# A change to a kernel

A Trainium2 kernel in Tile. Each change is traced through the code before it is run; then its result is given, and at the end why.

## The inputs

From the reference program:

~~~python
D_MODEL = 1024
BATCH = 1
SEQ = 512
DEPTH = 1
GRID_W = 64
CTX_LEN = 256
H_RET = 4
RET_DK = 128
RET_DV = 128
RET_W = H_RET * RET_DV
H_GDN = 4
GDN_DK = 128
GDN_DV = 128
GDN_W = H_GDN * GDN_DV
SHORT_CONV = 3
CHUNK = 128
ROPE_BASE = 10000.0
N_STATE = 2 * RET_W + 2 * GDN_W + 4 * H_GDN
N_QUERY = 2 * RET_W + 2 * GDN_W + 2 * D_MODEL
N_IN = N_STATE + N_QUERY
N_EXPERTS = 64
TOP_K = 8
N_GROUPS = 8
TOPK_GROUPS = 4
D_EXPERT = 256
D_SHARED = 256
ROUTED_SCALE = 2.5
EXPERT_BLOCK = 128
EPS = 1e-6
D_MIX = D_MODEL
CONV_CH = D_MIX // 2
CONV_WIDTH = 31
N_HEADS = 8
HEAD_DIM = (D_MIX - CONV_CH) // N_HEADS
ATTN_W = N_HEADS * HEAD_DIM
NA_ROWS = 8
NA_COLS = 16
QB_W = 16
KB_W = 32
N_EXPERTS_2 = 16
D_EXPERT_2 = 2048
EC_FACTOR = 2
N_MOD = 6
NEG_INF = -1e30
W_IN_COLS = 2 * CONV_CH + 3 * ATTN_W
_drawn_inputs = setup_inputs
def setup_inputs(seed=0):
    out = dict(first_inputs(seed))
    for name, value in second_inputs(seed + 1).items():
        if name != "x":
            out[name + "_2"] = value
    return out
def setup_inputs(seed=0):
    import zlib
    import numpy as np
    out = dict(_drawn_inputs(seed))
    spreads = {}
    factors = {'norm_mix_post': 3.65,
     'norm_ffn_post': 5.486,
     'ret_gn_w': 4.362,
     'gdn_norm_w': 4.1,
     'ctx_2': 3.268,
     'b_mod_2': 4.5,
     'norm_mix_g_2': 8.0,
     'conv_b_2': 8.0,
     'conv_ln_g_2': 8.0,
     'conv_ln_b_2': 8.0,
     'rpb_2': 8.0,
     'norm_ffn_g_2': 8.0}
    for name, (base, spread) in spreads.items():
        noise = np.random.default_rng([zlib.crc32(name.encode()), seed]).standard_normal(out[name].shape)
        drawn = base * np.exp(spread * noise) if base else spread * noise
        out[name] = jnp.asarray(drawn.astype(out[name].dtype))
    for name, factor in factors.items():
        out[name] = (out[name] * factor).astype(out[name].dtype)
    return out
~~~

## The kernel

This version passes the check below. Parts that the changes do not touch are left out, as marked.

~~~python
import itertools
from contextlib import ExitStack
from types import SimpleNamespace
import numpy as np
import concourse.bass as bass
import concourse.tile as tile
from concourse import mybir
from concourse._compat import with_exitstack
F32 = mybir.dt.float32
F32R = mybir.dt.float32r
BF = mybir.dt.bfloat16
I32 = mybir.dt.int32
U32 = mybir.dt.uint32
AF = mybir.ActivationFunctionType
OP = mybir.AluOpType
AX = mybir.AxisListType
PSUM = bass.MemoryType.PSUM
DRAM = bass.MemoryType.DRAM
P = 128
D = 1024
ND = 8
NX = 512
NC_ = 256
NT = 768
EPS = 1e-6
DK = 128
RSQ_DK = DK ** -0.5
NE, FE, CAP, XB = 64, 256, 128, 96
FIRST = 4
# ... lines 30 to 35 stand in the diff
O_NM = O_POS + 8
O_LS8 = O_NM + 4 * 32
O_TOK = O_LS8 + 64
O_ROOM = O_TOK + 4
O_END = O_ROOM + 64
O_COS, O_SIN, O_DF, O_DB = 0, 4 * 64, 4 * 64 + 4 * 128, 4 * 64 + 5 * 128
def make_consts():
    p = np.arange(128)[:, None]
    f = np.arange(128)[None, :]
    sq = np.zeros((N_SQ, 128, 128), np.float32)
    sq[C_ID] = p == f
    sq[C_UI] = p <= f
    sq[C_LI] = p >= f
    sq[C_US] = p < f
    sq[C_LS] = p > f
    sq[C_ONE] = 1.0
    sq[C_IOTA] = f + 0 * p
    tok = np.arange(NX)
    inv = (10000.0 ** (-np.arange(32, dtype=np.float32) / np.float32(32))).astype(np.float32)
    ang = np.concatenate([(tok // 64).astype(np.float32)[:, None] * inv,
                          (tok % 64).astype(np.float32)[:, None] * inv], axis=-1)
    cos = np.cos(ang).astype(np.float32).reshape(4, 128, 64).transpose(1, 0, 2).reshape(128, 256)
    sin = np.sin(ang).astype(np.float32)
    sin = np.concatenate([-sin, sin], axis=-1).reshape(4, 128, 128).transpose(1, 0, 2).reshape(128, 512)
# ... lines 60 to 67 left out
    pos[:, 6] = [NE - e + (FIRST - e) * 2 ** 17 if e < FIRST else NE - e for e in range(128)]
    room = np.broadcast_to(np.array(ROOM, np.float32), (128, NE))
    nm = np.zeros((128, 4, 32), np.float32)
    for n in range(4):
        b0 = min(max(16 * n - 8, 0), 32)
        for q in range(128):
# ... lines 74 to 76 left out
            for w in range(32):
                kc = b0 + w
                nm[q, n, w] = 0.0 if c0 <= kc < c0 + 16 else -1e30
    ls8 = np.broadcast_to(np.tril(np.ones((8, 8), np.float32), -1).reshape(1, 64), (128, 64))
    tok = i[:, None] + 128.0 * np.arange(4, dtype=np.float32)[None]
    kept = np.concatenate([sq.transpose(1, 0, 2).reshape(128, N_SQ * 128), pos, nm.reshape(128, 128), ls8, tok, room], axis=1)
    first = np.concatenate([cos, sin, np.maximum(f - p, 0), np.maximum(p - f, 0)], axis=1)
    return kept.astype(np.float32), first.astype(np.float32)
R_C, R_CC, R_GMIX, R_GFFN, R_CONV, R_RGN, R_GGN = 0, 8, 16, 24, 32, 68, 72
R_C2, R_CC2, R_GMIX2, R_GFFN2, R_CB2, R_LNG, R_LNB = 76, 84, 92, 100, 108, 112, 116
# ... lines 87 to 95 stand in the diff
    for _ in steps:
        for _ in range(n):
            yield
class K:
    def __init__(self, ctx, tc, a, out, dbg, stop):
        self.ctx, self.tc, self.a, self.out, self.dbg, self.stop = ctx, tc, a, out, dbg or {}, stop
        self.nc = tc.nc
        self.cp = ctx.enter_context(tc.tile_pool(name="cp", bufs=1))
        self.wp = ctx.enter_context(tc.tile_pool(name="wp", bufs=NW))
        self.up = ctx.enter_context(tc.tile_pool(name="up", bufs=1))
        self.pp = ctx.enter_context(tc.tile_pool(name="pp", bufs=8, space=PSUM))
        self.dp = ctx.enter_context(tc.tile_pool(name="dp", bufs=1, space=DRAM))
# ... lines 108 to 121 left out
    def ps(self, *shape):
        t = self.pp.tile([P, 512], F32, tag="b", name=self.nm("ps"))
        if not shape:
            return t
        return self.shaped(t[:, :int(np.prod(shape))], shape)
    def u(self, *shape, dt=F32, parts=P, name="u"):
        n = int(np.prod(shape))
        words = (n + 1) // 2 if dt == BF else n
        for tag, size, bufs in CLASSES:
            if words <= size:
                break
        else:
            raise ValueError(shape)
        t = self.up.tile([P, size * (2 if dt == BF else 1)], dt, tag=tag, bufs=bufs, name=self.nm(name))
        return self.shaped(t[:parts, :n], shape)
# ... lines 137 to 144 left out
    def wcols(self, name, c0, n):
        return self.wload(self.a[name][:, c0:c0 + n].rearrange("(k p) f -> p k f", p=P))
    def dump(self, name, ap, *idx):
        if name in self.dbg:
            d = self.dbg[name]
            self.nc.sync.dma_start(d[idx] if idx else d, ap)
    def rsqrt(self, x, n, name="rs"):
        nc = self.nc
        y, si, t = self.u(n, name=name), self.u(n, dt=I32, name="rqi"), self.u(n, name="rqu")
        nc.vector.tensor_scalar(si, x.bitcast(I32), 1, None, op0=OP.logical_shift_right)
        nc.vector.tensor_scalar(y.bitcast(I32), si, -1.0, float(0x5F3759DF), op0=OP.mult, op1=OP.add)
        nc.vector.tensor_mul(t, y, y)
        nc.vector.scalar_tensor_tensor(t, t, -0.5, x, op0=OP.mult, op1=OP.mult)
        nc.vector.scalar_tensor_tensor(y, t, 1.5, y, op0=OP.add, op1=OP.mult)
        nc.vector.tensor_mul(t, y, y)
        nc.vector.tensor_mul(t, t, x)
        c = self.u(n, name="rqc")
        nc.vector.tensor_scalar(c, t, 0.375, -1.25, op0=OP.mult, op1=OP.add)
        nc.vector.tensor_mul(c, c, t)
        nc.vector.scalar_tensor_tensor(y, c, 1.875, y, op0=OP.add, op1=OP.mult)
        return y
# ... lines 166 to 171 left out
    def three(l, r):
        n = range(len(l))
        return [(l[k][i], r[k][j]) for i, j in ((0, 0), (1, 0), (0, 1)) for k in n]
    def acc_mm(self, ps, pairs):
        n = len(pairs)
        for i, (l, r) in enumerate(pairs):
            self.nc.tensor.matmul(ps, l, r, start=(i == 0), stop=(i == n - 1))
    def transposes(self, ps, srcs, parts=P):
        for i, s in enumerate(srcs):
            self.nc.tensor.transpose(ps[:, i], s, self.ident[:parts, :parts])
    def start(self, *gens):
        self.chains += gens
    def wait(self, us):
        end = self.clock + us
        while self.clock < end:
            yield
    def tick(self):
        self.clock += 0.2
        for g in list(self.chains):
            if next(g, self) is self:
                self.chains.remove(g)
    def drain(self):
        while self.chains:
            self.tick()
    def dense(self, ps, pairs, every=2):
        n = len(pairs)
        for i, (l, r) in enumerate(pairs):
            self.nc.tensor.matmul(ps, l, r, start=(i == 0), stop=(i == n - 1))
            cols = max(int(np.prod(r.shape[1:])), 128) / 2400
            self.clock += cols if r.dtype == F32R else 4 * cols
            if i % every == every - 1:
                self.tick()
# ... lines 204 to 210 left out
    def setup(self):
# ... lines 212 to 215 left out
        self.cst = cp.tile([P, O_ROOM], F32, name="cst")
        nc.scalar.dma_start(self.cst, a["consts"][:, :O_ROOM])
        self.sq = lambda i: self.cst[:, i * 128:(i + 1) * 128]
        self.ident, self.ones = self.sq(C_ID), self.sq(C_ONE)
        self.pos = self.cst[:, O_POS:O_NM]
        pt = self.ps(2, P)
# ... lines 222 to 227 left out
        self.lg, self.alog, self.dtb = bc[:, 0:8], bc[:, 8:16], bc[:, 16:24]
# ... lines 229 to 234 left out
        nc.scalar.activation(e, src, AF.Exp, scale=-1.0)
# ... lines 236 to 240 left out
    def mod_part(self, w, b, cm, mcol, bk, pause):
        nc = self.nc
        brow, ps = self.u(512, name="brow"), self.ps()
        load = lambda k: self.wload(self.a[w][k * P:(k + 1) * P, bk * 2048:(bk + 1) * 2048])
        nxt = load(0)
        for k in range(ND):
            wt, nxt = nxt, load(k + 1) if k + 1 < ND else None
# ... lines 248 to 255 left out
        pt = self.ps(4, P)
# ... lines 257 to 274 left out
    def rms_stats(self, tiles):
        nc, n = self.nc, len(tiles)
        ss = self.u(n, name="ss")
        for t, x in enumerate(tiles):
            junk = self.u(D, name="junk")
# ... lines 280 to 282 left out
    def mod_cols(self, gcol, mcol, which_sc, r, tag):
        A = self.cp.tile([P, ND], F32, name="A" + tag)
# ... lines 285 to 287 left out
    def normed_T(self, tiles, A, B, name, perm=False):
        return self.feat_T(self.normed(tiles), A, B, name, perm)
    def normed(self, tiles):
        nc = self.nc
        rs = self.rms_stats(tiles)
# ... lines 293 to 326 left out
    def phase_a(self):
# ... lines 328 to 340 left out
        for i, _ in enumerate(self.mod_part("w_mod", 0, cm, mcol, 0, 3)):
# ... lines 342 to 347 left out
        self.drain()
# ... lines 349 to 360 left out
        gs = [SimpleNamespace(p=p, k=0, v=0, q=0, z=[]) for p in range(2)]
# ... lines 362 to 367 left out
        rs = [SimpleNamespace(p=p, z=[]) for p in range(2)]
# ... lines 369 to 387 left out
        tiles = [(2048, "a")]
# ... lines 389 to 403 left out
    def w_split(self, n, wait):
        for _ in range(wait):
# ... lines 406 to 417 left out
        for _ in self.w_split(n, 0):
# ... lines 419 to 424 left out
        ps = self.ps()[:, :n]
# ... lines 426 to 428 left out
        ps = self.ps()[:, :n]
# ... lines 430 to 442 left out
        pt = self.ps(6, 16)
# ... lines 444 to 447 left out
        be, la, g, gl, eg, egl, et, neg = [new(n) for n in ("be", "la", "g", "gl", "eg", "egl", "et", "neg")]
# ... lines 449 to 451 left out
        nc.vector.tensor_scalar(be, be, 1.0, None, op0=OP.add)
# ... lines 453 to 503 left out
        for ps, n in parts:
# ... lines 505 to 511 left out
        for t, (_, n) in zip(ts, parts):
# ... lines 513 to 521 left out
    def to_rows(self, ts, dsts, scale=1.0):
# ... lines 523 to 529 left out
        for pt, d in zip(pts, dsts):
            self.nc.scalar.activation(d, pt, AF.Copy, scale=scale)
    def unit_rows(self, dsts, scale):
        nc = self.nc
        ss = self.u(8, name="l2ss")
# ... lines 535 to 541 left out
        ss = ss[:, :c]
        nc.vector.tensor_scalar(ss, ss, 4.0 * EPS, None, op0=OP.add)
        rs = self.rsqrt(ss, c)
# ... lines 545 to 559 left out
        for pt, d in zip(pts, dsts):
# ... lines 561 to 651 left out
    def gdn_chain(self, g):
# ... lines 653 to 662 left out
        ss = self.u(8, name="oss")
# ... lines 664 to 667 left out
        rs = self.rsqrt(ss, 8)
# ... lines 669 to 671 left out
    def gdn_scan(self, g):
# ... lines 673 to 684 left out
        for step in range(6):
# ... lines 686 to 701 left out
            for i, (d, h) in enumerate(ch):
                n = n_(d)
                R = g.Rx[d][:, 4 * h + n] if n < 4 else g.Rc[d][:, 2 * h + n - 4]
# ... lines 705 to 769 left out
        ps = self.feat3(self.w_next()[0], self.hx, NX)
        t = self.u(NX, name="gsp")
        nc.scalar.activation(t, ps, AF.Tanh, scale=0.5)
        nc.gpsimd.dma_start(self.gsp[2 * dt_ + br], t)
    def gdn_inverse(self, g):
# ... lines 775 to 786 left out
        for _ in range(3):
# ... lines 788 to 803 left out
        def part(Ls, nI, d, b0, out):
            L = Ls[d]
            bs = slice(b0, b0 + nI)
            R, X = self.u(nI, P, name="R"), self.u(nI, 64, name="X")
# ... lines 808 to 876 left out
        live = []
# ... lines 878 to 915 left out
    def ret_feats(self, r):
# ... lines 917 to 922 left out
        for what, ts in (("k", 6), ("v", 6), ("q", 4)):
            w = self.w_next()
            for t in range(ts):
# ... lines 926 to 930 left out
                if what == "v" or t >= 4:
                    X, C = (r.Vx, r.Vc) if what == "v" else (r.Kx, r.Kc)
# ... lines 933 to 935 left out
    def ret_chain(self, r):
# ... lines 937 to 942 left out
        for h in range(2):
# ... lines 944 to 948 left out
            cur = [None, None]
# ... lines 950 to 997 left out
        st, mv, ve = self.u(8, 6, name="bst"), self.u(8, 2, name="bmv"), self.u(8, name="bve")
# ... lines 999 to 1004 left out
        rs = self.rsqrt(ve, 8)
# ... lines 1006 to 1010 left out
    def mix_out(self):
        nc = self.nc
        mT, parts = [self.u(2, NX, name="mT") for _ in range(4)], []
        raw = [[self.wrows(n, 256 * i, 2) for i in range(2)] for n in ("w_gdn_out", "w_ret_out")]
        for br in (1, 0):
# ... lines 1016 to 1019 left out
            ws, ys = [], []
# ... lines 1021 to 1041 left out
    def mix_rows(self):
# ... lines 1043 to 1048 left out
        A = self.mod_cols(self.col[:, R_GFFN:R_GFFN + 8], mcol, 4, 0, "f1")
        rows, self.Af = [G], A
        for cols, n in ((A, "Ar"), (mcol[:, 24:32, 0], "Br")):
            rows.append(self.bcast_row(cols, n))
            self.tick()
        return rows
    def square_split(self, raw, hf, wait):
        if hf == 0:
            self.wsq = [[], []]
        for w in raw:
            for _ in range(wait):
                yield
            hi, lo = self.split(w[:, :, hf * 512:hf * 512 + 512], (2, 512), self.nc.gpsimd, "wq")
            self.wsq[hf] += [(hi[:, j], lo[:, j]) for j in range(2)]
    def square_mm(self, x, raw, step):
        for hf in range(2):
            while len(self.wsq[hf]) < ND:
                self.tick()
            if hf == 0:
                self.start(self.square_split(raw, 1, 2))
            for t in range(4):
                ps = self.ps()
                self.dense(ps, self.three([[v[:, t * P:(t + 1) * P] for v in x[k]] for k in range(ND)], self.wsq[hf]), 6)
                step(t, hf, ps)
    def phase_b(self):
        nc, a, cp, mcol, mT = self.nc, self.a, self.cp, self.mcol, self.mT
        self.h2d = self.dp.tile([NX, D], F32, name="h2d")
        self.acc = self.dp.tile([NX, D], F32, name="acc")
        self.x1 = [self.u(D, name="xr") for _ in range(4)]
        for t in range(4):
# ... lines 1079 to 1148 stand in the diff
        wkv = [self.wcols("w_in_2", 1536 + 256 * i, 256) for i in range(2)]
        self.overflow()
        wkv += [self.wcols("w_in_2", 1536 + 256 * i, 256) for i in (2, 3)]
        ys = [self.u(D, name="moe") for _ in range(4)]
        for t in range(4):
            nc.sync.dma_start(ys[t], self.acc[t * P:(t + 1) * P])
            self.dump("moe1", ys[t], slice(t * P, t * P + P))
        self.x2 = self.x1
# ... lines 1157 to 1168 left out
        self.drain()
    def to_mixer(self, ys, G):
        nc, mcol = self.nc, self.mcol2
        st = []
        for p in range(2):
            ss = self.u(2, name="ss")
# ... lines 1175 to 1177 left out
        for p in range(2):
            nc.vector.tensor_scalar(st[p], st[p], 1.0 / D, EPS, op0=OP.mult, op1=OP.add)
            rs, ss = self.rsqrt(st[p], 2), self.u(2, name="ss")
            for i in range(2):
                y, x = ys[2 * p + i], self.x2[2 * p + i]
                nc.vector.scalar_tensor_tensor(y, y, rs[:, i:i + 1], G, op0=OP.mult, op1=OP.mult)
                (nc.vector if i else nc.gpsimd).tensor_add(x, x, y)
                self.dump("x2", x, slice((2 * p + i) * P, (2 * p + i) * P + P))
                nc.scalar.activation(self.u(D, name="junk"), x, AF.Square, accum_out=ss[:, i:i + 1])
            st[p] = ss
            yield
        for p in range(2):
            nc.vector.tensor_scalar(st[p], st[p], 1.0 / D, EPS, op0=OP.mult, op1=OP.add)
            rs = self.rsqrt(st[p], 2)
            for i in range(2):
                t = 2 * p + i
                if i:
                    nc.scalar.activation(ys[t], self.x2[t], AF.Copy, scale=rs[:, i:i + 1])
                else:
                    nc.vector.tensor_scalar(ys[t], self.x2[t], rs[:, i:i + 1], None, op0=OP.mult)
            yield
        while not self.kv_done:
            yield
        B, self.hp = mcol[:, 0:8, 0], []
        for k in range(ND):
            if k % 2 == 0:
                hi, lo = [self.u(2, NX, dt=F32R, name="hp" + c) for c in "hl"]
            pt, raw = self.ps(4, P), self.u(NX, name="hpr")
            self.transposes(pt, [x[:, k * P:(k + 1) * P] for x in ys])
            turned = lambda v: v.rearrange("p (m r c) -> p r m c", m=8, c=8)
            src = pt.rearrange("p t f -> p (t f)").rearrange("p (r m c) -> p r m c", m=8, c=8)
            nc.scalar.activation(turned(hi[:, k % 2]), src, AF.Identity, scale=self.A2x[:, k:k + 1], bias=B[:, k:k + 1])
# ... lines 1210 to 1216 stand in the diff
        v = self.u(1, name="fv")
        nc.vector.tensor_add(v, ss[:, 0:1], ss[:, 1:2])
        nc.vector.tensor_scalar(v, v, 1.0 / D, EPS, op0=OP.mult, op1=OP.add)
        rs = self.rsqrt(v, 1)
        for hf in range(2):
            h = slice(hf * 512, hf * 512 + 512)
# ... lines 1223 to 1230 stand in the diff
            if i == 0:
# ... lines 1232 to 1263 stand in the diff
        ss = self.u(n, name="ss")
        for t, x in enumerate(tiles):
            nc.scalar.activation(self.u(D, name="junk"), x, AF.Square, accum_out=ss[:, t:t + 1])
            yield
        nc.vector.tensor_scalar(ss, ss, 1.0 / D, EPS, op0=OP.mult, op1=OP.add)
        rs = self.rsqrt(ss, n)
        for t, x in enumerate(tiles):
            nc.vector.tensor_scalar(x, x, rs[:, t:t + 1], None, op0=OP.mult)
        for _ in range(wait):
            yield
        for k in range(ND):
# ... lines 1275 to 1278 left out
            nc.scalar.copy(bigs[-1][:, k % per], pt.rearrange("p t f -> p (t f)"))
            yield
    def route_setup(self):
        nc, cp, a = self.nc, self.cp, self.a
        self.wr = self.u(ND, NE, name="wr")
        nc.scalar.dma_start(self.wr, a["w_router"].rearrange("(k p) e -> p k e", p=P))
        shift = self.ps()[:, :NE]
        self.acc_mm(shift, [(self.mcol[:, 24 + k:25 + k, 0].to_broadcast([P, P]), self.wr[:, k]) for k in range(ND)])
        self.lsh = self.u(NE, name="lsh1")
        nc.scalar.copy(self.lsh, shift)
        nc.vector.tensor_mul(self.wr, self.wr, self.Af[:, :, None].to_broadcast([P, ND, NE]))
        self.rbias = self.u(NE, name="rbias")
        nc.scalar.dma_start(self.rbias, a["router_bias"].to_broadcast([P, NE]))
        mk = self.mk = self.u(2, P, dt=BF, name="mk")
        nc.vector.tensor_copy(mk[:, 0], self.sq(C_US))
        nc.vector.memset(mk[:, 1], 1.0)
        self.selb = self.u(4, NE, dt=BF, name="selb")
        self.pm, self.wts = self.u(4, NE, name="pm"), self.u(4, NE, name="wtsk")
        self.sconst = self.u(4, 3, dt=BF, name="sconst")
        nc.vector.tensor_copy(self.sconst[:, :, 0], self.pos[:, 5:6].to_broadcast([P, 4]))
        for t in range(4):
            nc.vector.memset(self.sconst[:, t, 1:2], float(P * t))
        nc.vector.memset(self.sconst[:, :, 2], 1.0)
        self.aux = self.u(4, NE, 3, dt=BF, name="aux")
        self.iota4 = self.sq(C_IOTA)[:, None, :].to_broadcast([P, 4, P])
# ... lines 1304 to 1356 stand in the diff
        nc.vector.tensor_sub(r, w, aux[:, :, :, 0])
        nc.vector.tensor_copy(aux[:, :, :, 1], r)
        nc.vector.tensor_sub(r, r, aux[:, :, :, 1])
        nc.vector.tensor_copy(aux[:, :, :, 2], r)
    def slot_mm(self, ps, G, aux):
        self.acc_mm(ps[:, 0:3], [(G[:, t], self.sconst[:, t]) for t in range(4)])
        self.acc_mm(ps[:, 3:6], [(G[:, t], aux[:, t]) for t in range(4)])
    def slot_cols(self, ps, n):
        nc = self.nc
        idx, f, w = self.u(n, dt=I32, name="sidx"), self.u(n, name="sf"), self.u(n, name="sw")
        c = self.u(n, 6, name="sc")
# ... lines 1368 to 1375 left out
        for _ in self.slots_steps(b0):
            self.clock += 1.0
    def slots_steps(self, b0):
        nc = self.nc
        pm, aux, c0 = (self.pm, self.aux, b0) if b0 < FIRST else (self.pms, self.auxs, b0 - FIRST)
        n = min(4, len(BLOCKS) - b0)
        bank, G = self.ps(), []
        ps = self.shaped(bank[:, :6 * n], (n, 6))
        for i in range(n):
            G.append(self.u(4, P, dt=BF, name="G"))
            nc.vector.tensor_tensor(G[i], self.iota4, pm[:, :, c0 + i:c0 + i + 1].to_broadcast([P, 4, P]), op=OP.is_equal)
        yield from self.wait(W5)
        for i in range(n):
            self.slot_mm(ps[:, i], G[i], aux[:, :, c0 + i])
        idx, sw = self.slot_cols(ps, n)
        for i in range(n):
            self.table[b0 + i] = idx[:, i:i + 1], sw[:, i:i + 1]
# ... lines 1393 to 1395 left out
            self.four = self.nc.sync.value_load(self.order[:, i // 4:i // 4 + 1], min_val=0, max_val=NE ** 4 - 1)
        return self.nc.s_assert_within((self.four >> (6 * (i % 4))) & (NE - 1), 0, NE - 1,
                                       skip_runtime_bounds_check_because="six bits of the number")
    def first(self, st):
        while self.routed < 4:
# ... lines 1401 to 1407 stand in the diff
            w = self.wload(src)
            return [w[:, 0:4], w[:, 4:8]]
        ts = [self.u(4, FE, name="wu") for _ in range(2)]
        for j in range(2):
            self.nc.sync.dma_start(ts[j], src[:, 4 * j:4 * j + 4])
        return ts
    def load_down(self, src):
        ts = [self.u(D, name="wd") for _ in range(2)]
# ... lines 1416 to 1425 stand in the diff
    def ex_gather(self, b, table=None):
        c = CAP if table else BLOCKS[b][2]
        xg = self.xg[b % 4][:c]
        idx, sw = [v[:c] for v in table or self.table[b]]
        self.nc.gpsimd.indirect_dma_start(out=xg, out_offset=None, in_=self.h2d,
                                          in_offset=bass.IndirectOffsetOnAxis(ap=idx, axis=0),
                                          bounds_check=NX - 1, oob_is_err=False)
        return {"xg": xg, "idx": idx, "sw": sw, "c": c}
    def ex_split(self, w, lo):
        out = []
        for raw, eng in zip(w, lo):
            hi, low = self.split(raw, (4, FE), eng, name="we")
            out += [(hi[:, k], low[:, k]) for k in range(4)]
# ... lines 1439 to 1444 stand in the diff
            self.transposes(pt, [s["xg"][:, (4 * h + k) * P:(4 * h + k + 1) * P] for k in range(4)], c)
            hi, lo = self.split(pt, (4, c), name="xT")
            s["xT"] += [(hi[:, k], lo[:, k]) for k in range(4)]
    def ex_gu(self, s, w, i):
# ... lines 1449 to 1455 stand in the diff
            nc.vector.tensor_mul(h, h, s["ps"][:, 1])
    def ex_hT(self, s):
        nc, c = self.nc, s["c"]
        pt = self.ps(2, c)
        self.transposes(pt, [s["h"][:, k * P:(k + 1) * P] for k in range(2)], c)
        s["hT"] = self.u(2, c, name="ehT")
        nc.vector.tensor_copy(s["hT"], pt)
    def ex_down(self, s):
        nc, c = self.nc, s["c"]
        y = self.u(D, name="ey")[:c]
        for hf in range(2):
            ps = self.ps()[:c]
            self.acc_mm(ps, [(s["hT"][:, k], s["wd"][k][:, hf * 512:(hf + 1) * 512]) for k in range(2)])
            if hf == 0:
# ... lines 1470 to 1509 stand in the diff
        self.acc_mm(pc[:NE, 0:1], [(self.selb[:, t], self.mk[:, 1, 0:1]) for t in range(4)])
        self.acc_mm(pc[:NE, NE:2 * NE], [(self.mk[:, 1, :NE], self.selb[:, t]) for t in range(4)])
        key, place = self.u(1, parts=NE, name="okey"), self.u(1, parts=NE, name="oplace")
        keys, R = self.u(NE, parts=NE, name="okeys"), self.u(FIRST + NE, parts=NE, name="orank")
        nc.gpsimd.memset(R, 0.0)
        nc.scalar.copy(self.cnt, pc[:NE, 0:1])
        nc.vector.scalar_tensor_tensor(key, pc[:NE, 0:1], float(2 * NE), self.pos[:NE, 6:7], op0=OP.mult, op1=OP.add)
# ... lines 1517 to 1520 left out
        nc.tensor.transpose(kr[:NE, 0:NE], self.pos[:NE, 6:7].to_broadcast([NE, NE]), self.ident[:NE, :NE])
        nc.vector.scalar_tensor_tensor(keys, keys, float(2 * NE), kr[:NE, 0:NE], op0=OP.mult, op1=OP.add)
        nc.vector.tensor_scalar(keys, keys, key, None, op0=OP.is_gt)
        nc.vector.tensor_reduce(place, keys, axis=AX.X, op=OP.add)
        nc.vector.tensor_scalar(R[:, 1:NE + 1], self.sq(C_IOTA)[:NE, 0:NE], place, None, op0=OP.is_equal)
        room = self.u(1, parts=NE, name="oroom")
        nc.vector.tensor_mul(keys, R[:, 1:NE + 1], self.room)
        nc.vector.tensor_reduce(room, keys, axis=AX.X, op=OP.add)
        nc.vector.tensor_copy(R[:, FIRST:FIRST + 1], R[:, FIRST + 1:FIRST + 2])
        for src, dst in ((self.pm, pT), (self.wts, wT)):
# ... lines 1531 to 1533 left out
            nc.scalar.copy(dst, pt[:NE])
# ... lines 1535 to 1545 left out
        ps = self.ps(2, 4, nb)
# ... lines 1547 to 1555 left out
        self.w_parts(self.auxs, w, self.u(4, nb, name="wres"))
        self.sorted, self.own = True, (room, pT, wT)
    def over_plan(self):
# ... lines 1559 to 1565 left out
        nc.vector.tensor_reduce(ex, ge, axis=AX.X, op=OP.add)
# ... lines 1567 to 1582 left out
        for t in range(4):
            px = self.ps(2, XB)
            tok, vs = slice(t * P, (t + 1) * P), []
# ... lines 1586 to 1609 left out
    def over_slots(self, k8):
        nc = self.nc
        aux, r = self.u(4, 1, 3, dt=BF, name="oaux"), self.u(4, 1, name="ores")
# ... lines 1613 to 1615 left out
        ps = self.ps(1, 6)
        self.slot_mm(ps[:, 0], G, aux[:, :, 0])
        return self.slot_cols(ps, 1)
    def overflow(self):
        nc, tc = self.nc, self.tc
        n = nc.values_load(self.nX, min_val=0, max_val=XB)
        with tc.For_i(0, n, 1) as x:
# ... lines 1623 to 1626 left out
            wg, wu, wd = self.expert_split(self.expert_loads(nc.sync.value_load(cell, min_val=0, max_val=NE - 1), 0))
            idx, sw = self.over_slots(k8)
# ... lines 1629 to 1651 left out
        pt = self.ps(1, P)
# ... lines 1653 to 1704 left out
    def conv_tail(self, ys):
# ... lines 1706 to 1717 left out
        st, mv, ve = self.u(4, 6, name="cst"), self.u(4, 2, name="cmv"), self.u(4, name="cve")
# ... lines 1719 to 1724 left out
        rs = self.rsqrt(ve, 4)
# ... lines 1726 to 1773 left out
        for _ in half(0):
            next(taps, None)
        for _ in taps:
            pass
        return (qT, kT, ((Vt[0], Vt[1]), (Vb[0], Vb[1]), (Vb[1], Vb[2]), (Vt[2], Vt[3]))), half(1)
    def attention(self, qkv, dense, fill):
# ... lines 1780 to 1784 left out
        st, bts, pos, sums = {}, {}, {}, {}
# ... lines 1786 to 1871 left out
        for _ in fill:
            pass
    def phase_d(self):
        nc, cp, mcol = self.nc, self.cp, self.mcol2
        wo = self.wo2
        wr = self.u(ND, NE2, name="wr2")
# ... lines 1878 to 1882 left out
        A = self.mod_cols(self.col[:, R_GFFN2:R_GFFN2 + 8], mcol, 4, 0, "f2")
        G = self.bcast_row(mcol[:, 16:24, 0], "G21")
        Ar, Br = self.bcast_row(A, "Ar2"), self.bcast_row(mcol[:, 24:32, 0], "Br2")
# ... lines 1886 to 1888 left out
        mk = self.mk2 = self.u(2, P, dt=BF, name="mk2")
# ... lines 1890 to 1893 left out
        lsh = self.u(NE2, name="lsh")
        nc.scalar.copy(lsh, shift)
        nc.vector.tensor_mul(wr, wr, A[:, :, None].to_broadcast([P, ND, NE2]))
        hs, sums = [None] * 4, [self.u(2, name="ss") for _ in range(4)]
        xT = [None] * 4
# ... lines 1899 to 1908 left out
        self.drain()
# ... lines 1910 to 1912 left out
        xT = self.expert2_in(0, hs)
        for e in range(NE2):
            nxt = (lambda: self.expert2_in(e + 1, hs)) if e + 1 < NE2 else (lambda: None)
            xT = self.expert2(e, xT, gh, nxt)
    def split_row(self, cols, name):
        nc = self.nc
        dst, ps = self.u(512, name=name), self.ps(4, P)
# ... lines 1920 to 1927 left out
    def afford(self, t, hf, ss, Ar, Br, hs, w, lsh, xT, aff):
        nc, x = self.nc, self.x2[t]
        yield
        pt = self.ps(4, P)
# ... lines 1932 to 1939 left out
        rs = self.rsqrt(v, 1)
        yield
        ps = self.ps()
        self.acc_mm(ps[:, :NE2], [(xT[:, k], w[:, k]) for k in range(ND)])
        yield
        lg, mx, sm, af = self.u(NE2, name="lg2"), self.u(1, name="mx2"), self.u(1, name="sm2"), self.wt2[:, t]
        nc.vector.scalar_tensor_tensor(lg, ps[:, :NE2], rs, lsh, op0=OP.mult, op1=OP.add)
        nc.vector.tensor_reduce(mx, lg, axis=AX.X, op=OP.max, negate=True)
        nc.scalar.activation(af, lg, AF.Exp, bias=mx, accum_out=sm)
# ... lines 1949 to 1954 left out
        nc.scalar.activation(h, x, AF.Copy, scale=rs)
# ... lines 1956 to 1967 left out
        pt = self.ps(4, NE2)
        self.transposes(pt, [cur[:, t * P:(t + 1) * P] for t in range(4)], NE2)
        sel, selb = self.u(4, NE2, name="sel2"), self.u(4, NE2, dt=BF, name="selb2")
        nc.vector.tensor_scalar(selb, pt, -1e29, None, op0=OP.is_lt)
        nc.vector.tensor_scalar(sel, pt, -1e29, None, op0=OP.is_lt)
        pp = self.ps(4, NE2)
# ... lines 1974 to 1976 left out
        nc.vector.scalar_tensor_tensor(self.sl2, pp, 1.0, sel, op0=OP.add, op1=OP.mult)
# ... lines 1978 to 1989 left out
        xg, xT = self.u(4, P, name="xg2"), self.u(2, 4, CAP2, name="xT2")
        nc.vector.tensor_copy(xg.rearrange("p a b -> p (a b)"), px)
        pt = self.ps(4, P)
        self.transposes(pt, [xg[:, c] for c in range(4)])
        nc.scalar.copy(xT, pt.rearrange("p c (j s) -> p j c s", j=2))
        xT = xT.rearrange("p j c s -> p (j c) s")
# ... lines 1996 to 2004 left out
        pt = self.ps(4, P)
# ... lines 2006 to 2030 left out
        hT = [self.u(4, P, name="hT2") for _ in range(2)]
# ... lines 2032 to 2039 left out
        py = self.ps()
# ... lines 2041 to 2052 left out
        ss = self.u(8, name="ss")
# ... lines 2054 to 2122 left out
~~~

## The check

Each version is built for the chip and then run in the instruction-level simulator with its race detector on. The run must end, and the outputs must be finite and agree with the reference within bounds. A version can fail by a data race, a semaphore race, a deadlock, NaN or inf, wrong values, a read of memory that it has not written, or a refusal by the build. The simulator fills memory that was never written with NaN and refuses most reads of bytes that still belong to an earlier tile. Tile gives a tile its slot at its first write; tiles of one tag take their slots in the order in which the code first writes them, while other ready work may be reordered; a deadlock over slots is found when the kernel is built.

## Change 1, to the kernel above

~~~diff
--- before.py
+++ after.py
@@ -30,6 +30,7 @@
 FALLING = ((1, 192), (3, 128), (4, 104), (4, 96), (4, 88), (4, 80), (4, 76), (8, 72), (8, 64), (8, 56), (8, 48), (4, 40))
 ROOM = [CAP] * FIRST + [c for n, c in FALLING for _ in range(n)]
 BLOCKS = [(r, lo, min(c - lo, CAP)) for r, c in enumerate(ROOM) for lo in range(0, c, CAP)]
+NB, NS = len(BLOCKS), NX // CAP
 C_ID, C_UI, C_LI, C_US, C_LS, C_ONE, C_IOTA = range(7)
 N_SQ = 7
 O_POS = N_SQ * 128
@@ -87,9 +88,9 @@
 NE2, FE2, CAP2 = 16, 2048, 64
 BIG = float(1 << 20)
 NW = 4
-AHEAD, EARLY = 1, 3
-EVERY = 4
-W1, W2, W3, W4, W5 = 5.5, 1.8, 5.0, 6.0, 3.0
+AHEAD, EARLY, SPREAD = 1, (1, 2, 3, 3), 3
+OFTEN = 3
+W1, W2, W4, W5 = 5.5, 1.8, 6.0, 3.0
 TAPS = 16
 CLASSES = (("z", 64, 12), ("s", 128, 24), ("u1", 256, 8), ("u2", 512, 12), ("u4", 1024, 30))
 def slowly(steps, n):
@@ -1079,70 +1080,70 @@
             nc.scalar.dma_start(self.x1[t], a["x"][t * P:(t + 1) * P])
         G, Ar, Br = self.rows1
         self.route_setup()
-        hT, mixed = [None] * 4, [[self.u(2, name="ss")] for _ in range(4)]
+        mixed = [[self.u(2, name="ss")] for _ in range(4)]
+        self.xT1, self.mixes, self.sq1 = {}, {}, [self.u(2, name="ss") for _ in range(2)]
         def step(t, hf, ps):
             m = self.u(512, name="mx")
             nc.scalar.activation(self.u(512, name="junk2"), ps, AF.Square, scale=0.5, accum_out=mixed[t][0][:, hf:hf + 1])
             nc.vector.tensor_mul(m, ps, G[:, hf * 512:hf * 512 + 512])
             mixed[t].append(m)
             if hf:
-                hT[t] = self.u(ND, P, name="h2T")
-                self.start(self.to_experts(t, mixed[t], Ar, Br, hT[t]))
+                self.start(self.to_experts(t, mixed[t]))
+            if hf and t % 2:
+                self.start(self.route(t - 1, Ar, Br))
         self.square_mm(mT, self.wo, step)
         self.xg = [self.u(D, name="xg") for _ in range(4)]
         for t in range(4):
             nc.gpsimd.memset(self.xg[t], 0.0)
-            nc.scalar.dma_start(self.acc[t * P:(t + 1) * P], self.xg[t])
-        self.tok = self.u(4, dt=I32, name="tok")
-        nc.vector.tensor_copy(self.tok, self.cst[:, O_TOK:O_TOK + 4])
-        wsh = self.wcols("w_sh_gate", 0, 256), self.wcols("w_sh_up", 0, 256)
-        raw = {e: self.expert_loads(e, e) for e in range(EARLY)}
+        raw = {NE: self.weights_loads(a["w_sh_gate"], a["w_sh_up"], a["w_sh_down"], 0)}
+        raw.update((e, self.expert_loads(e, e)) for e in range(EARLY[0]))
         st = {}
         self.start(self.first(st))
-        self.shared(hT, *wsh)
-        self.drain()
-        n, nxt, nl, ws = len(BLOCKS), 2, EARLY, {}
-        for b in range(n + 1):
+        n, nxt, nl, ws = NS + NB, NS + 2, EARLY[0], {NE: self.expert_split(raw.pop(NE))}
+        key = lambda p: (NE, P * p) if p < NS else BLOCKS[p - NS][:2]
+        for t in range(NS):
+            st[t] = {"c": CAP, "sw": 1.0, "row": t}
+        for p in range(n + 1):
+            b = p - NS
+            if p == 0:
+                self.ex_T(st[0])
             if b == 0:
-                self.ex_T(st[0])
                 self.start(self.sort_plan())
             while b + 2 == FIRST and not self.sorted:
                 self.tick()
-            if b + 2 == FIRST or b >= FIRST and b % 4 == 0 and b + 4 < n:
+            if b + 2 == FIRST or b >= FIRST and b % 4 == 0 and b + 4 < NB:
                 self.slots(FIRST if b < FIRST else b + 4)
-            while nxt < min(n, b + 4) and nxt in self.table:
-                st[nxt] = self.ex_gather(nxt)
+            while b >= 0 and nxt < min(n, p + 4) and nxt - NS in self.table:
+                st[nxt] = self.ex_gather(nxt - NS)
                 nxt += 1
-            while nl < min(n, b + 1 + AHEAD):
+            while nl < (EARLY[p] if p < NS else min(NB, b + 1 + AHEAD)):
                 r, lo, _ = BLOCKS[nl]
                 if lo == 0:
                     raw[r] = self.expert_loads(r if r < FIRST else self.expert_at(nl - FIRST), r)
                 nl += 1
-            if b == 0:
-                ws[0] = self.expert_split(raw.pop(0))
-            if b < n:
-                cur = ws[BLOCKS[b][0]]
-                st[b]["wd"] = cur[2]
-                if b + 1 < n and BLOCKS[b + 1][1] == 0:
-                    r = BLOCKS[b + 1][0]
+            if p < n:
+                cur = ws[key(p)[0]]
+                st[p]["wd"] = cur[2]
+                if p + 1 < n and key(p + 1)[1] == 0:
+                    r = key(p + 1)[0]
                     ws[r] = self.expert_split(raw.pop(r))
-                self.ex_gu(st[b], cur[0], 0)
-            if b > 0:
-                self.ex_hT(st[b - 1])
-            if b < n:
-                self.ex_gu(st[b], cur[1], 1)
-            if b + 1 < n:
-                self.ex_T(st[b + 1])
-            if b > 0:
-                self.ex_down(st.pop(b - 1))
+                self.ex_gu(st[p], cur[0], 0)
+            if p > 0:
+                self.ex_hT(st[p - 1])
+            if p < n:
+                self.ex_gu(st[p], cur[1], 1)
+            if p + 1 < n:
+                while p + 1 not in st:
+                    self.tick()
+                self.ex_T(st[p + 1])
+            if p > 0:
+                self.ex_down(st.pop(p - 1))
             self.tick()
             if b == 8:
                 self.start(slowly(self.over_plan(), 4))
-            if b == n - 9:
-                self.start(self.shared_down())
-            if b == n - 13:
+            if p == n - 13:
                 self.start(slowly(self.ctx2_rows(), 6))
-            if b == n - 5:
+            if p == n - 5:
                 gb = self.load_bcast("norm_ffn_post")
                 G = self.bcast_row(mcol[:, 40:48, 0], "G2")
                 nc.gpsimd.tensor_mul(G, G, gb)
@@ -1210,7 +1211,7 @@
             nc.vector.tensor_scalar(turned(raw), src, self.A2x[:, k:k + 1], B[:, k:k + 1], op0=OP.mult, op1=OP.add)
             nc.gpsimd.tensor_sub(lo[:, k % 2], raw, hi[:, k % 2].bitcast(F32))
             self.hp.append((hi[:, k % 2], lo[:, k % 2]))
-    def to_experts(self, t, mixed, Ar, Br, hT):
+    def to_experts(self, t, mixed):
         nc, x = self.nc, self.x1[t]
         ss = mixed[0]
         yield
@@ -1223,8 +1224,7 @@
             nc.vector.scalar_tensor_tensor(x[:, h], mixed[1 + hf], rs, x[:, h], op0=OP.mult, op1=OP.add)
         xT = self.u(ND, P, name="x1T")
         yield from self.wait(W1)
-        sq = self.u(1, name="ss")
-        nc.scalar.activation(self.u(D, name="junk"), x, AF.Square, accum_out=sq)
+        nc.scalar.activation(self.u(D, name="junk"), x, AF.Square, accum_out=self.sq1[t // 2][:, t % 2:t % 2 + 1])
         for i in range(2):
             pt = self.ps(4, P)
             self.transposes(pt, [x[:, k * P:(k + 1) * P] for k in range(4 * i, 4 * i + 4)])
@@ -1232,32 +1232,7 @@
                 nc.scalar.copy(xT[:, 0:4], pt)
             else:
                 nc.vector.tensor_copy(xT[:, 4:8], pt)
-        nc.vector.tensor_scalar(sq, sq, 1.0 / D, EPS, op0=OP.mult, op1=OP.add)
-        rs = self.rsqrt(sq, 1)
-        yield from self.wait(W2)
-        ps = self.ps()
-        lg = ps[:, :NE]
-        self.acc_mm(lg, [(xT[:, k], self.wr[:, k]) for k in range(ND)])
-        yield
-        lgs = self.u(NE, name="lgs")
-        nc.vector.scalar_tensor_tensor(lgs, lg, rs, self.lsh, op0=OP.mult, op1=OP.add)
-        self.start(self.moved(t, rs, Ar, Br, hT))
-        yield from self.route(t, lgs)
-    def moved(self, t, rs, Ar, Br, hT):
-        nc, mix = self.nc, self.u(D, name="mix")
-        nc.vector.scalar_tensor_tensor(mix, self.x1[t], rs, Ar, op0=OP.mult, op1=OP.mult)
-        nc.gpsimd.tensor_add(mix, mix, Br)
-        nc.scalar.dma_start(self.h2d[t * P:(t + 1) * P], mix)
-        self.dump("h2", mix, slice(t * P, t * P + P))
-        yield from self.wait(W3)
-        for i in range(2):
-            pt = self.ps(4, P)
-            self.transposes(pt, [mix[:, k * P:(k + 1) * P] for k in range(4 * i, 4 * i + 4)])
-            if i == 0:
-                nc.scalar.copy(hT[:, 0:4], pt)
-            else:
-                nc.vector.tensor_copy(hT[:, 4:8], pt)
-        self.ready += 1
+        self.xT1[t] = xT
     def rows_T(self, tiles, bigs, name, wait):
         nc, n = self.nc, len(tiles)
         per = 1024 // (n * P)
@@ -1304,53 +1279,77 @@
         self.cnt = cp.tile([NE, 1], F32, name="cnt")
         self.room = self.u(NE, parts=NE, name="room")
         nc.scalar.dma_start(self.room, a["consts"][:NE, O_ROOM:])
-        self.ready = self.routed = 0
+        self.routed = 0
         self.sorted, self.table = False, {}
-    def route(self, t, lg):
-        nc = self.nc
-        sc, bi, sel = [self.u(NE, name=n) for n in ("rsc", "rbi", "rsel")]
+    def route(self, t, Ar, Br):
+        nc = self.nc
+        while t + 1 not in self.xT1:
+            yield
+        sq = self.sq1[t // 2]
+        nc.vector.tensor_scalar(sq, sq, 1.0 / D, EPS, op0=OP.mult, op1=OP.add)
+        rs = self.rsqrt(sq, 2)
+        yield from self.wait(W2)
+        ps = self.ps(2, NE)
+        for i in range(2):
+            self.acc_mm(ps[:, i], [(self.xT1[t + i][:, k], self.wr[:, k]) for k in range(ND)])
+        yield
+        lg = self.u(2, NE, name="lgs")
+        for i in range(2):
+            nc.vector.scalar_tensor_tensor(lg[:, i], ps[:, i], rs[:, i:i + 1], self.lsh, op0=OP.mult, op1=OP.add)
+        sc, bi, sel = [self.u(2, NE, name=n) for n in ("rsc", "rbi", "rsel")]
         nc.scalar.activation(sc, lg, AF.Exp, scale=-1.0)
+        for i in range(2):
+            mix = self.u(D, name="mix")
+            nc.scalar.activation(mix, self.x1[t + i], AF.Copy, scale=rs[:, i:i + 1])
+            nc.gpsimd.tensor_mul(mix, mix, Ar)
+            nc.gpsimd.tensor_add(mix, mix, Br)
+            nc.scalar.dma_start(self.h2d[(t + i) * P:(t + i + 1) * P], mix)
+            self.dump("h2", mix, slice((t + i) * P, (t + i + 1) * P))
+            self.mixes[t + i] = mix
         nc.vector.tensor_scalar(sc, sc, 1.0, None, op0=OP.add)
         nc.vector.reciprocal(sc, sc)
-        nc.vector.tensor_add(bi, sc, self.rbias)
-        m8 = self.u(8, 8, name="m8")
-        b3 = bi.rearrange("p (g j) -> p g j", j=8)
-        for i in range(8):
+        nc.vector.tensor_add(bi, sc, self.rbias[:, None, :].to_broadcast([P, 2, NE]))
+        m8 = self.u(16, 8, name="m8")
+        b3 = bi.rearrange("p t (g j) -> p (t g) j", j=8)
+        for i in range(16):
             nc.vector.max(m8[:, i], b3[:, i])
-        gs = self.u(8, name="gs")
-        nc.vector.tensor_add(gs, m8[:, :, 0], m8[:, :, 1])
-        gt, eq = self.u(8, 8, name="ggt"), self.u(8, 8, name="geq")
-        s3 = [P, 8, 8]
-        g_o, g_i = gs[:, None, :].to_broadcast(s3), gs[:, :, None].to_broadcast(s3)
-        ls8 = self.cst[:, O_LS8:O_LS8 + 64].rearrange("p (g j) -> p g j", g=8)
+        gs = self.u(2, 8, name="gs")
+        nc.vector.tensor_add(gs.rearrange("p t g -> p (t g)"), m8[:, :, 0], m8[:, :, 1])
+        gt, eq = self.u(2, 8, 8, name="ggt"), self.u(2, 8, 8, name="geq")
+        s4 = [P, 2, 8, 8]
+        g_o, g_i = gs[:, :, None, :].to_broadcast(s4), gs[:, :, :, None].to_broadcast(s4)
+        ls8 = self.cst[:, O_LS8:O_LS8 + 64].rearrange("p (o g j) -> p o g j", o=1, g=8).to_broadcast(s4)
         nc.vector.tensor_tensor(gt, g_o, g_i, op=OP.is_gt)
         nc.vector.tensor_tensor(eq, g_o, g_i, op=OP.is_equal)
         nc.vector.tensor_mul(eq, eq, ls8)
         nc.vector.tensor_add(gt, gt, eq)
-        keep, km = self.u(8, name="keep"), self.u(8, name="km")
-        nc.vector.tensor_reduce(keep, gt, axis=AX.X, op=OP.add)
+        keep, km = self.u(16, name="keep"), self.u(16, name="km")
+        nc.vector.tensor_reduce(keep, gt.rearrange("p t g j -> p (t g) j"), axis=AX.X, op=OP.add)
         nc.vector.tensor_scalar(keep, keep, 4.0, None, op0=OP.is_lt)
         nc.vector.tensor_scalar(km, keep, 1e30, -1e30, op0=OP.mult, op1=OP.add)
+        s3 = [P, 16, 8]
         nc.vector.tensor_mul(b3, b3, keep[:, :, None].to_broadcast(s3))
         nc.vector.tensor_add(b3, b3, km[:, :, None].to_broadcast(s3))
-        v8 = self.u(8, name="v8")
-        nc.vector.max(v8, bi)
-        nc.vector.match_replace(sel, v8, bi, -3e30)
-        nc.vector.tensor_scalar(self.selb[:, t], sel, -2e30, None, op0=OP.is_lt)
+        v8 = self.u(2, 8, name="v8")
+        for i in range(2):
+            nc.vector.max(v8[:, i], bi[:, i])
+            nc.vector.match_replace(sel[:, i], v8[:, i], bi[:, i], -3e30)
+        nc.vector.tensor_scalar(self.selb[:, t:t + 2], sel, -2e30, None, op0=OP.is_lt)
         nc.vector.tensor_scalar(sel, sel, -2e30, None, op0=OP.is_lt)
         yield from self.wait(W4)
-        pp = self.ps()
-        self.acc_mm(pp[:, :NE], [(self.mk[:, 1], self.selb[:, i]) for i in range(t)] + [(self.mk[:, 0], self.selb[:, t])])
-        wts, ws = self.wts[:, t], self.u(1, name="ws")
+        pp = self.ps(2, NE)
+        for j in range(2):
+            self.acc_mm(pp[:, j], [(self.mk[:, 1], self.selb[:, i]) for i in range(t + j)] + [(self.mk[:, 0], self.selb[:, t + j])])
+        wts, ws = self.wts[:, t:t + 2], self.u(2, name="ws")
         nc.vector.tensor_mul(wts, sc, sel)
         nc.vector.tensor_reduce(ws, wts, axis=AX.X, op=OP.add)
         nc.vector.reciprocal(ws, ws)
-        nc.vector.tensor_scalar(wts, wts, ws, 2.5, op0=OP.mult, op1=OP.mult)
-        pm = self.pm[:, t]
-        nc.vector.scalar_tensor_tensor(pm, pp[:, :NE], 1.0, sel, op0=OP.add, op1=OP.mult)
+        nc.vector.scalar_tensor_tensor(wts, wts, 2.5, ws[:, :, None].to_broadcast([P, 2, NE]), op0=OP.mult, op1=OP.mult)
+        pm = self.pm[:, t:t + 2]
+        nc.vector.scalar_tensor_tensor(pm, pp, 1.0, sel, op0=OP.add, op1=OP.mult)
         nc.vector.tensor_scalar(pm, pm, -1.0, None, op0=OP.add)
-        self.w_parts(self.aux[:, t:t + 1], wts.rearrange("p (o e) -> p o e", o=1), self.u(1, NE, name="wres"))
-        self.routed += 1
+        self.w_parts(self.aux[:, t:t + 2], wts, self.u(2, NE, name="wres"))
+        self.routed += 2
     def w_parts(self, aux, w, r):
         nc = self.nc
         nc.vector.tensor_copy(aux[:, :, :, 0], w)
@@ -1401,7 +1400,7 @@
             yield
         yield from self.slots_steps(0)
         for i in range(2):
-            st[i] = self.ex_gather(i)
+            st[NS + i] = self.ex_gather(i)
     def load_up(self, src, i):
         src = src.rearrange("(k p) f -> p k f", p=P)
         if not i:
@@ -1416,10 +1415,12 @@
         for k in range(2):
             self.nc.sync.dma_start(ts[k], src[k * P:(k + 1) * P])
         return ts
+    def weights_loads(self, gate, up, down, r):
+        g, u = [self.load_up(w, 0 < r < SPREAD or i) for i, w in enumerate((gate, up))]
+        return g, u, self.load_down(down)
     def expert_loads(self, e, r):
-        a, e = self.a, slice(e, e + 1) if isinstance(e, int) else bass.ds(e, 1)
-        g, u = [self.load_up(a[n][e].rearrange("o d f -> (o d) f"), 0 < r < EARLY or i) for i, n in enumerate(("w_gate", "w_up"))]
-        return g, u, self.load_down(a["w_down"][e].rearrange("o f d -> (o f) d"))
+        e = slice(e, e + 1) if isinstance(e, int) else bass.ds(e, 1)
+        return self.weights_loads(*[self.a[n][e].rearrange("o a b -> (o a) b") for n in ("w_gate", "w_up", "w_down")], r)
     def expert_split(self, raw):
         v, g = self.nc.vector, self.nc.gpsimd
         return self.ex_split(raw[0], (v, v)), self.ex_split(raw[1], (v, g)), raw[2]
@@ -1439,6 +1440,10 @@
         return out
     def ex_T(self, s):
         nc, c = self.nc, s["c"]
+        if "row" in s:
+            while s["row"] not in self.mixes:
+                self.tick()
+            s["xg"] = self.mixes.pop(s["row"])
         s["xT"] = []
         for h in range(2):
             pt = self.ps(4, c)
@@ -1449,7 +1454,7 @@
         nc, c = self.nc, s["c"]
         if i == 0:
             s["ps"] = self.ps(2, FE)[:c]
-        self.dense(s["ps"][:, i], self.three(s["xT"], w), ND)
+        self.dense(s["ps"][:, i], self.three(s["xT"], w), OFTEN if "row" in s else ND)
         if i == 1:
             h = s["h"] = self.u(FE, name="eh")[:c]
             nc.scalar.activation(h, s["ps"][:, 0], AF.Silu)
@@ -1470,40 +1475,11 @@
                 nc.scalar.activation(y[:, 0:512], ps, AF.Copy, scale=s["sw"])
             else:
                 nc.vector.tensor_scalar(y[:, 512:], ps, s["sw"], None, op0=OP.mult)
+        if "row" in s:
+            nc.scalar.dma_start(self.acc[s["row"] * P:(s["row"] + 1) * P], y)
+            return
         nc.gpsimd.indirect_dma_start(out=self.acc, out_offset=bass.IndirectOffsetOnAxis(ap=s["idx"], axis=0),
                                      in_=y, in_offset=None, bounds_check=NX - 1, oob_is_err=False, compute_op=OP.add)
-    def shared(self, hT, wg, wu):
-        nc = self.nc
-        gu = [self.u(2, NX, name="gush") for _ in range(2)]
-        for t in range(4):
-            for _ in range(16):
-                if self.ready <= t:
-                    self.tick()
-            for j in range(2):
-                ps = self.ps(2, P)
-                for i, w in enumerate((wg, wu)):
-                    self.dense(ps[:, i], [(w[:, k, j * P:(j + 1) * P], hT[t][:, k]) for k in range(ND)], EVERY)
-                nc.scalar.copy(gu[j][:, :, t * P:(t + 1) * P], ps)
-        self.drain()
-        self.hsh = [self.u(NX, name="hsh") for _ in range(2)]
-        for h, g in zip(self.hsh, gu):
-            nc.scalar.activation(h, g[:, 0], AF.Silu)
-            nc.gpsimd.tensor_mul(h, h, g[:, 1])
-    def shared_down(self):
-        nc, hs = self.nc, self.hsh
-        wd = self.load_down(self.a["w_sh_down"])
-        for _ in range(18):
-            yield
-        for t in range(4):
-            y = self.u(D, name="ysh")
-            for hf in range(2):
-                ps = self.ps()
-                self.acc_mm(ps, [(hs[k][:, t * P:(t + 1) * P], wd[k][:, hf * 512:(hf + 1) * 512]) for k in range(2)])
-                nc.scalar.copy(y[:, hf * 512:(hf + 1) * 512], ps)
-                yield
-                yield
-            nc.gpsimd.indirect_dma_start(out=self.acc, out_offset=bass.IndirectOffsetOnAxis(ap=self.tok[:, t:t + 1], axis=0),
-                                         in_=y, in_offset=None, bounds_check=NX - 1, oob_is_err=False, compute_op=OP.add)
     def sort_plan(self):
         nc = self.nc
         pc = self.ps()
~~~

### Trace

1. The hunks in order.
- Constants: `NB, NS = len(BLOCKS), 4`; `EARLY` becomes a tuple; `SPREAD`, `OFTEN` added; `W3`, `EVERY` removed.
- `phase_b` head: `hT` tiles go; `sq1` is two 2-column tiles (tag z); `route` starts once per tile pair; the zero fill of `acc` and `tok` go; the shared weights load as `raw[NE]` through pool `wp` and tag u4.
- Main loop: index `p`, four shared blocks ahead of the `NB` expert blocks; `self.drain()` removed.
- `to_experts`: square sum into `sq1`; stores `xT1[t]`; `moved` removed.
- `route`: two tiles at once, writes `mix` (u4), `h2d`, `selb`, `wts`, `pm`, `aux`; PSUM tag b.
- `first`: keys `st[NS + i]`.
- `weights_loads` split from `expert_loads`.
- `ex_T`, `ex_gu`, `ex_down`: a `"row"` case, plain store to `acc`; `shared`, `shared_down` removed.

2. Counts. `FALLING` holds 1+3+4·5+8·4+4 = 60 ranks, plus `FIRST` = 64 = `NE`. Only 192 splits, into blocks (4,0,128) and (4,128,64), so `NB` = 65 and `n` = 69. The key `NE` = 64 is above every rank 0..63. `b == 8` is unchanged; `p == n - 13` is b = 52 = 65 − 13, as before.

3. Is each weight loaded before its split? `key(0)` = (64,0), `key(1..3)` have second member 128, 256, 384, so there is no split at p = 0..2. Loads: `raw[0]` before the loop, `nl` = 1. p=0: 1 < 1, none. p=1: `raw[1]`. p=2: `raw[2]`. p=3: none; `key(4)` = (0,0) pops `raw[0]`. p=4 (b=0): limit min(65,2), none; pops `raw[1]`. p=5 pops `raw[2]`. p=6 (b=2): limit 4, loads and pops `raw[3]`. From there the old rule holds. At p=68 no split follows; p=69 runs only `ex_hT` and `ex_down` of `st[68]`. Every pop finds its entry.

4. Do the build-time spin loops end? `ex_T(st[0])` ticks until `mixes` has row 0; `route(0)` needs `xT1[1]`, set by a running chain, then a clock wait that each `tick` advances by 0.2. At p=3 `while p + 1 not in st` waits for `first`, which needs `routed` = 2+2 = 4 and then sets `st[4]`, `st[5]` in one step. `nxt` = 6 gathers table entry 2, filled by `slots_steps(0)` with n = 4. All loops end.

5. `route(t)` tests only `t + 1 not in self.xT1`: can `xT1[t]` be missing? `to_experts(t)` starts earlier, runs the same `W1` wait from an earlier clock, and stands earlier in `chains`. Both `sq1` columns are therefore written by `accum_out` before `tensor_scalar(sq, sq, ...)`.

6. Can `route(2)` read `selb[:, 0:2]` unwritten? `route(0)` starts two `dense` groups earlier and passes identical waits, writing `selb[:, t:t + 2]` before `wait(W4)`. For t=2, j=1 the pairs are `selb` 0,1,2 with ones and 3 with `mk[:, 0]`: the prefix count is right.

7. PSUM groups. `ps(2, NE)` uses columns 0..63 and 64..127 of one bank. Group 1's `start=True` clears the bank's bits, but group 0 has all its matmuls issued by then; the Trainium skill, "PSUM — Partial Sum Buffer", states that matmuls complete in program order and that only bits, not data, are cleared. Both halves survive, for `ps` and for `pp`.

8. Shapes. `m8` is 128 words (tag s), `gt`/`eq` 128, `keep`/`km` 16 (z), `lg`, `sc`, `bi`, `sel` 128 (s, moved from z). `b3` merges (t g) with strides 64 and 8·8: contiguous. `ls8`, `g_o`, `g_i` have three free dims, the count already carried by `turned(...)` in vector code. `scalar_tensor_tensor(wts, wts, 2.5, ws bcast)` gives wts·2.5/sum. Each vector instruction has at most one PSUM input. The two `gpsimd` ops touch only SBUF (`mix`, `Ar`, `Br`), provided `bcast_row` returns SBUF; the old `gpsimd.tensor_add(mix, mix, Br)` shows it for `Br`, and `Ar` comes from the same call.

9. Who writes `acc` first now? `ex_down(st[t])` at p = t+1 stores rows t·128 to t·128+127, t = 0..3, the last at p=4. The first scatter-add is `ex_down(st[4])` at p=5, later in code order, on the `dp` tile `acc` that Tile tracks. All 512 rows hold the shared result before an accumulate reads them. `scale=1.0` and the float scalar are immediates. The store is issued from `nc.scalar` without cast or accumulate, which the Trainium skill, "DMA: Bandwidth & Descriptors", allows for that queue. The removed `tok` served `shared_down` only among printed lines.

10. Can the gather read `h2d` early? `first` gathers only after `routed` reaches 4, and each `route` issues its `h2d` stores before that increment. `xg` is still zeroed by `memset`.

11. Shared values. `mix` = x·rs·Ar + Br as before. `ex_T` transposes `mix` with c = 128; `h` = silu(gate)·up with FE = 256 = `D_SHARED`; `wd` is `w_sh_down`. `ex_gu` ticks inside an open group, but the chains take other PSUM tiles and read only their own completed groups.

12. Slot pressure, tag u4 (30 slots). At p=0 the printed lines hold: `x1` 4, `xg` 4, `xT` up to 4, `raw[NE]` 2+2, `raw[0]` 2+2, splits of `ws[NE]` 8 if each 4×256 part is u4, `mix` up to 4, `Ar`, `Br`, `G`, `junk`. That reaches about 30 or more. Releases: `raw[NE]` up halves after the split, `xT` after the router matmuls, `G` and `mT` after `square_mm`. The split tiles are first written before `mix` in code order and are freed only after `ex_gu(st[3])`, which needs `mix` 3. Held until then: 4+4+8+2+4+2 = 24, plus `raw[1]` 6 at p=1 and `raw[2]` 6 at p=2.

13. Is that a cycle? It depends on whether all four `mix` and the last `xT` are first written before `raw[1]`. `to_experts(3)` allocates `xT` and writes it after `W1`; `route(2)` writes `mix` about 7.3 clock units after its start. p=0 advances the clock by 48·0.107 plus 16 ticks = about 8.3, after the ticks in `ex_T(st[0])`, so `mix` 2 and 3 precede `raw[1]`, and `Ar`, `Br`, `xT` are free by then. At p=2: `x1` 4, `xg` 4, splits 8, `wd` 2, `raw[0]` 4, `raw[1]` 6, `mix` 3 one, `raw[2]` 6 gives 35 on that count, with `ey` still to come. The body of `split` and tiles held from earlier phases are left out. The old code held `raw[0..2]` (16), `x1`, `xg` and splits of two experts (16) at b=0, which gives 40 on the same count, so the count overstates against the passing constant; some of those tiles are not u4 or free earlier. The count at p=2 is below the old one, and no cycle follows.

14. Pool `wp` (4 slots): `raw[NE]` gate and `raw[0]` gate take two, against three before (`wsh` twice, `raw[0]`).

15. Weighing. No printed line gives a certain fault. The possible one is a slot deadlock on u4 at p=1..3, which the printed lines cannot total. The riskiest new access is the first scatter-add into `acc`, closed by `nc.scalar.dma_start(self.acc[s["row"] * P:...], y)` for all four rows earlier in code order. The forecast is a pass.

Verdict before the run: it passes the check (chance of passing: 62 in 100).

### Result

The version passed the check.

## Why change 1 passed

A near version deadlocked:

~~~text
DeadlockException: Deadlock detected!
Tile weh_1439_6926 (needed by I-6928, InstTensorCopy from kernel.py::169) is waiting for a slot of tag 'u4' of pool 'up' (bufs=30); all of that tag's slots are held by Ar_1264_6156, Br_1269_6178, wd_1420_6888, wd_1421_6889, wd_1425_6898, wd_1426_6899, wd_1431_6910, wd_1432_6911, wd_1437_6922, wd_1438_6923, wu_1418_6884, wu_1419_6885, wu_1423_6894, wu_1424_6895, wu_1427_6902, wu_1428_6903, wu_1429_6906, wu_1430_6907, wu_1433_6914, wu_1434_6915, wu_1435_6918, wu_1436_6919, xg_1413_6874, xg_1414_6875, xg_1415_6876, xg_1416_6877, xr_1331_6459, xr_1332_6460, xr_1333_6461, xr_1334_6462.
[cut]
~~~

From that version to this one:

~~~diff
--- before.py
+++ after.py
@@ -89,5 +89,5 @@
 BIG = float(1 << 20)
 NW = 4
-AHEAD, EARLY = 1, 3
+AHEAD, EARLY, SPREAD = 1, (1, 2, 3, 3), 3
 OFTEN = 3
 W1, W2, W4, W5 = 5.5, 1.8, 6.0, 3.0
@@ -1097,8 +1097,8 @@
             nc.gpsimd.memset(self.xg[t], 0.0)
         raw = {NE: self.weights_loads(a["w_sh_gate"], a["w_sh_up"], a["w_sh_down"], 0)}
-        raw.update((e, self.expert_loads(e, e)) for e in range(EARLY))
+        raw.update((e, self.expert_loads(e, e)) for e in range(EARLY[0]))
         st = {}
         self.start(self.first(st))
-        n, nxt, nl, ws = NS + NB, NS + 2, EARLY, {NE: self.expert_split(raw.pop(NE))}
+        n, nxt, nl, ws = NS + NB, NS + 2, EARLY[0], {NE: self.expert_split(raw.pop(NE))}
         key = lambda p: (NE, P * p) if p < NS else BLOCKS[p - NS][:2]
         for t in range(NS):
@@ -1117,5 +1117,5 @@
                 st[nxt] = self.ex_gather(nxt - NS)
                 nxt += 1
-            while nl < min(NB, b + 1 + AHEAD):
+            while nl < (EARLY[p] if p < NS else min(NB, b + 1 + AHEAD)):
                 r, lo, _ = BLOCKS[nl]
                 if lo == 0:
@@ -1417,5 +1417,5 @@
         return ts
     def weights_loads(self, gate, up, down, r):
-        g, u = [self.load_up(w, 0 < r < EARLY or i) for i, w in enumerate((gate, up))]
+        g, u = [self.load_up(w, 0 < r < SPREAD or i) for i, w in enumerate((gate, up))]
         return g, u, self.load_down(down)
     def expert_loads(self, e, r):
~~~

The weakest place is pool tag u4: `("u4", 1024, 30)` gives 30 slots, and the change splits the shared weights before the loop, `{NE: self.expert_split(raw.pop(NE))}`, while raw weights are held. The rule, from the check's description: a tile takes its slot at first write, and one tag's first writes keep code order, so a tile that finds all of its tag's slots held by tiles whose last readers depend on it, or on tiles queued behind it, never starts.

The near version loads `range(EARLY)` = 3 experts before that split. The message lists 30 holders: `Ar`, `Br` (2), `wd` (8), `wu` (12), `xg` (4), `xr` (4). The code yields the same: shared and expert 0 hold 2 `wu` each (r = 0 sends the gate through `wload`), experts 1 and 2 hold 4 each, and each of the four sets holds 2 `wd`. `weh_1439_6926`, likely the hi part of the first gate split (`name="we"`), needs one more, and every holder's last reader stands behind it: `wu` waits for later split tiles, `Ar` and `Br` for `mix`, `xr` for readers later than `mix`, `xg` for gathers that need `mix`, and `wd` for `ex_down`. The build yields no program.

Here `range(EARLY[0])` loads expert 0 alone: 30 − 12 = 18 held, room for 8 split tiles if each is u4. `EARLY[p]` brings `raw[1]` at p=1 and `raw[2]` at p=2; by p=2 `Ar` and `Br` have had their last printed readers in `route(2)`. The simulator pass settles nothing about the chip.

The trace in hindsight. The forecast was right, but the slot risk was closed by a loose comparison. Steps 3 and 12 found the staggered loads and the u4 pressure. Step 12 is false in "Held until then: 4+4+8+2+4+2 = 24": the last 2 are unnamed, and both candidates, `Ar` with `Br` or the shared up halves, are free before `ex_gu(st[3])`, so 22. Step 13's 35 assumes all `x1`, `xg`, splits and three raw sets live together against 30 slots, left unresolved by "the count overstates". Its "no cycle follows" does not follow from a count below 40: the near version counts 30 + 8 = 38 at the split and deadlocked, and the message shows `wu`, `wd`, `xg`, `xr` and `weh` all in u4. Steps 8, 12 and 13 rested on left-out `bcast_row`, `split` and `wload`. The pass settles the u4 doubt; the message confirms `Ar`, `Br` as u4 holders.

To carry over. When a change moves loads or a split earlier in a pool tag with fixed `bufs`, count by name the holders at the first write of each new tile, in code order, and where they fill all `bufs` slots check that at least one holder's last reader does not depend on that tile or on tiles queued behind it.
